# A change to a kernel

A Trainium2 kernel in raw Bass. Each change is traced through the code before it is run; then its result is given, and at the end why.

## The inputs

From the reference program:

~~~python
D_MODEL = 1024
BATCH = 1
SEQ = 128
DEPTH = 2
DEC_BATCH = 1
DEC_SEQ = 256
PAST_LEN = 128
GRID_W = 64
HEAD_DIM = 64
NA_HEADS = 4
NA_WIDTH = NA_HEADS * HEAD_DIM
NA_WIN_ROWS = 8
NA_WIN_COLS = 16
NA_QBLK_COLS = 16
NA_KBLK_COLS = NA_QBLK_COLS + NA_WIN_COLS
SC_WIDTH = 256
DA_HEADS = 4
DA_DIM = 64
DA_QK_WIDTH = 2 * DA_HEADS * DA_DIM
DA_V_WIDTH = DA_HEADS * 2 * DA_DIM
MIX_WIDTH = NA_WIDTH + SC_WIDTH + DA_V_WIDTH
IN_WIDTH = 3 * NA_WIDTH + 3 * SC_WIDTH + 2 * DA_QK_WIDTH + DA_V_WIDTH
IN_SPLITS = (NA_WIDTH, 2 * NA_WIDTH, 3 * NA_WIDTH,
             3 * NA_WIDTH + SC_WIDTH, 3 * NA_WIDTH + 2 * SC_WIDTH, 3 * NA_WIDTH + 3 * SC_WIDTH,
             3 * NA_WIDTH + 3 * SC_WIDTH + DA_QK_WIDTH, 3 * NA_WIDTH + 3 * SC_WIDTH + 2 * DA_QK_WIDTH)
QBLK = 128
ROPE_BASE = 10000.0
N_EXPERTS = 16
N_EXPERT_GROUPS = 4
EXPERTS_PER_GROUP = N_EXPERTS // N_EXPERT_GROUPS
TOP_K = 2
D_EXPERT = 256
DEEPNORM_ALPHA = (2 * DEPTH) ** 0.25
LN_EPS = 1e-5
def setup_inputs(seed: int = 0) -> dict:
    key = jax.random.key(seed)
    def nrm(i, shape, std):
        return jax.random.normal(jax.random.fold_in(key, i), shape, jnp.float32) * std
    D = D_MODEL
    return {
        "x_prompt": nrm(0, (BATCH, SEQ, D), 1.0),
        "x_sample": nrm(1, (DEC_BATCH, DEC_SEQ, D), 1.0),
        "cache_na_k": nrm(2, (DEC_BATCH, DEPTH, PAST_LEN, NA_HEADS, HEAD_DIM), 1.0),
        "cache_na_v": nrm(3, (DEC_BATCH, DEPTH, PAST_LEN, NA_HEADS, HEAD_DIM), 1.0),
        "cache_da_k": nrm(4, (DEC_BATCH, DEPTH, PAST_LEN, 2 * DA_HEADS, DA_DIM), 1.0),
        "cache_da_v": nrm(5, (DEC_BATCH, DEPTH, PAST_LEN, DA_HEADS, 2 * DA_DIM), 1.0),
        "c": nrm(6, (DEC_BATCH, D), 1.0),
        "c_ctx": nrm(7, (D,), 1.0),
        "w_mod": nrm(8, (DEPTH, D, 6 * D), 0.5 * D ** -0.5),
        "b_mod": nrm(9, (DEPTH, 6 * D), 0.02),
        "w_in": nrm(10, (DEPTH, D, IN_WIDTH), D ** -0.5),
        "na_rel_bias": nrm(11, (DEPTH, NA_HEADS, 2 * NA_WIN_ROWS - 1, 2 * NA_WIN_COLS - 1), 0.1),
        "sc_conv_w": nrm(12, (DEPTH, 3, SC_WIDTH), 3 ** -0.5),
        "sc_conv_b": nrm(13, (DEPTH, SC_WIDTH), 0.02),
        "da_lambda": nrm(14, (DEPTH, 4, DA_DIM), 0.1),
        "da_norm_g": 1.0 + nrm(15, (DEPTH, 2 * DA_DIM), 0.02),
        "w_out": nrm(16, (DEPTH, MIX_WIDTH, D), DEEPNORM_BETA * MIX_WIDTH ** -0.5),
        "ln1_g": 1.0 + nrm(17, (DEPTH, D), 0.02),
        "ln1_b": nrm(18, (DEPTH, D), 0.02),
        "w_router": nrm(19, (D, N_EXPERTS), D ** -0.5),
        "b_router": nrm(20, (N_EXPERTS,), 0.01),
        "moe_w1": nrm(21, (DEPTH, N_EXPERTS, D, D_EXPERT), D ** -0.5),
        "moe_w3": nrm(22, (DEPTH, N_EXPERTS, D, D_EXPERT), D ** -0.5),
        "moe_w2": nrm(23, (DEPTH, N_EXPERTS, D_EXPERT, D), DEEPNORM_BETA * D_EXPERT ** -0.5),
        "ln2_g": 1.0 + nrm(24, (DEPTH, D), 0.02),
        "ln2_b": nrm(25, (DEPTH, D), 0.02),
    }
def setup_inputs(seed=0):
    import zlib
    import numpy as np
    out = dict(_drawn_inputs(seed))
    spreads = {}
    factors = {'cache_na_k': 7.546,
     'cache_na_v': 6.631,
     'na_rel_bias': 64.0,
     'sc_conv_b': 30.94,
     'da_lambda': 4.216,
     'da_norm_g': 28.77,
     'b_router': 2.704}
    for name, (base, spread) in spreads.items():
        noise = np.random.default_rng([zlib.crc32(name.encode()), seed]).standard_normal(out[name].shape)
        drawn = base * np.exp(spread * noise) if base else spread * noise
        out[name] = __import__('jax').numpy.asarray(drawn.astype(out[name].dtype))
    for name, factor in factors.items():
        out[name] = (out[name] * factor).astype(out[name].dtype)
    return out
~~~

## The kernel

This version passes the check below. Parts that the changes do not touch are left out, as marked.

~~~python
from contextlib import ExitStack
import numpy as np
import concourse.bass as bass
from concourse import mybir
ALU = mybir.AluOpType
ACT = mybir.ActivationFunctionType
AX = mybir.AxisListType
F32 = mybir.dt.float32
BF16 = mybir.dt.bfloat16
U32 = mybir.dt.uint32
P = 128
D = 1024
KC = D // P
DEPTH = 2
TILES = 3
T = TILES * P
LAT = 2 * P
GRID_W = 64
DA_HEADS = 4
NA_HEADS = 4
DH = 64
E = 16
# ... lines 23 to 25 left out
PAIRS = E // 2
# ... lines 27 to 30 left out
ALPHA = (2 * DEPTH) ** 0.25
EPS = 1e-5
MASKED = -1.0e30
# ... lines 34 to 43 stand in the diff
PIECES = [("dak", 0), ("dak", 1), ("daq", 0), ("daq", 1), ("nak", 0), ("naq", 0),
# ... lines 45 to 47 left out
V_COL = {"dav": 0, "nav": 512}
# ... lines 49 to 52 left out
SLOT_BANK = {"A": 0, "B": 2, "C": 4, "D": 6, "E": 7}
STEPS = [("da", h, t) for h in range(DA_HEADS) for t in range(TILES)] + \
        [("na", h, t) for h in range(NA_HEADS) for t in range(TILES)]
# ... lines 56 to 62 stand in the diff
        for j in range(TILES if piece in V_COL else 2):
            jobs.append((("proj", proj), "BCA"[proj % 3]))
# ... lines 65 to 73 left out
    for i, (kind, h, t) in enumerate(STEPS):
# ... lines 75 to 78 left out
        jobs.append((("probT", i), "D"))
        if t == 0:
            jobs.append((("out", kind, h), "E"))
# ... lines 82 to 90 stand in the diff
        assert name not in plan, name
        plan[name] = (slot, turn[slot])
# ... lines 93 to 102 stand in the diff
        def sb(name, shape, dt=F32):
            return ctx.enter_context(nc.sbuf_tensor(name, shape, dt))
        def sem(name):
            return ctx.enter_context(nc.semaphore(name))
        big = sb("big", [P, RING * ITEM + 2 * TILES * D + 4608])
        ring = big[:, 0:RING * ITEM].rearrange("p (s n) -> p s n", s=RING)
# ... lines 109 to 116 left out
        cache = sb("cache", [P, 1536])
        bias = attn[:, 0:1536].rearrange("p (h s c) -> p h s c", h=NA_HEADS, s=6)
        probs = attn[:, 1536:3840].rearrange("p (b m k) -> p b m k", b=3, m=2)
        probT = attn[:, 3840:4608].rearrange("p (b k t) -> p b k t", b=2, k=3)
        mod2_b = attn[:, 0:4096].rearrange("p (c v d) -> p c v d", c=2, v=2)
# ... lines 122 to 128 stand in the diff
        convp = sb("convp", [P, 2, 4])
        lamv = sb("lamv", [P, 4, 64])
        lamc = sb("lamc", [P, 2])
        lams = sb("lams", [P, 8])
        gain = sb("gain", [P, P])
# ... lines 134 to 137 left out
        condT = sb("condT", [P, KC, 32])
# ... lines 139 to 163 left out
        psum = ctx.enter_context(nc.psum_tensor("psum", [P, 8, 512], F32))
# ... lines 165 to 171 left out
        h2 = shared[:, 0:3072].rearrange("p (t d) -> p t d", t=TILES)
# ... lines 173 to 183 left out
        arrived = [sem(f"arrived{s}") for s in range(RING)]
        ring_free = sem("ring_free")
        full = {s: sem(f"full_{s}") for s in SLOT_BANK}
        free = {s: sem(f"free_{s}") for s in SLOT_BANK}
        dve_done, act_done, pool_done = sem("dve_done"), sem("act_done"), sem("pool_done")
        const_in_s, x_in_s, layer_in_s = sem("const_in"), sem("x_in"), sem("layer_in")
        bmod_in_s = sem("bmod_in")
        ln_in_s = sem("ln_in")
        cond_exp, cond_ready = sem("cond_exp"), sem("cond_ready")
        constb_ready = sem("constb_ready")
        lam_dot, lam_exp = sem("lam_dot"), sem("lam_exp")
# ... lines 195 to 201 stand in the diff
        bias_ready = sem("bias_ready")
        max_ready, prob_ready, av_done = sem("max_ready"), sem("prob_ready"), sem("av_done")
        ms_ready, rms_ready, on_ready, mix_sc = sem("ms_ready"), sem("rms_ready"), sem("on_ready"), sem("mix_sc")
        h2_ready, h2_stored = sem("h2_ready"), sem("h2_stored")
        mask_ready, sel_ready, sidx_ready = sem("mask_ready"), sem("sel_ready"), sem("sidx_ready")
        table_ready = sem("table_ready")
        pair_done = sem("pair_done")
        expert_in = [sem(f"expert_in{q}") for q in range(BUFS)]
        xg_in, gcol_ready = sem("xg_in"), sem("gcol_ready")
        xT_full, xT_ready, up_full, up_exp, hid_ready, hidT_full, hidT_ready, down_full, yo_ready, yo_stored = (
            sem(n) for n in ("xT_full", "xT_ready", "up_full", "up_exp", "hid_ready", "hidT_full", "hidT_ready",
                             "down_full", "yo_ready", "yo_stored"))
        filled = sem("filled")
        silu_step = sem("silu_step")
        pick_in = [sem(f"pick_in{i}") for i in range(6)]
        x_out = sem("x_out")
        def bank(name, n=1):
            b = SLOT_BANK[plan[name][0]]
            return psum[:, b:b + n, :] if n > 1 else psum[:, b, :]
        def claim(eng, L, name):
            slot, turn = plan[name]
            eng.wait_ge(free[slot], L * turns[slot] + turn + 1)
        def produced(ins, name):
            ins.then_inc(full[plan[name][0]], 1)
        def await_product(eng, L, name):
            slot, turn = plan[name]
            eng.wait_ge(full[slot], L * turns[slot] + turn + 1)
        def read_out(ins, name):
            ins.then_inc(free[plan[name][0]], 1)
# ... lines 231 to 236 stand in the diff
                at[0] = 0
                eng.sem_clear(done)
            def link(ins):
                at[0] += 1
# ... lines 241 to 246 stand in the diff
        def stop_here(eng, name):
            eng.sem_inc(passed[name], 1)
# ... lines 249 to 262 stand in the diff
                for r in range(E):
                    q = r % BUFS
                    if r >= BUFS:
                        sp.wait_ge(pair_done, L * PAIRS + ((r - BUFS) // 2 + 2))
# ... lines 267 to 271 left out
                    with sp.Else():
                        sp.sem_inc(expert_in[q], 16)
# ... lines 274 to 280 stand in the diff
                for k in range(n):
# ... lines 282 to 288 stand in the diff
                        ins = pe.matmul(bank(("mod", v))[32 * g:32 * g + 32, 0:256], condT[:, k, :],
                                        w[g][:, k, :], start=(k == 0), stop=(k == KC - 1),
                                        skip_group_check=True)
# ... lines 292 to 297 stand in the diff
                src = kT[:, c, :] if c < 4 else qT[:, c - 4, :]
                ins = pe.matmul(bank(("rope", c))[:, 0:LAT], swap, src[:, P:P + LAT], start=True, stop=True)
                produced(ins, ("rope", c))
            def score(L, i):
                kind, h, t = STEPS[i]
                claim(pe, L, ("score", i))
                if i == 0:
                    pe.wait_ge(roped, L * 8 + 8)
                    await_read(pe, L, "cacheT")
# ... lines 307 to 318 left out
            def values(kind, h, t, kc):
                w, col = (P, P * h) if kind == "da" else (DH, 512 + DH * h)
# ... lines 321 to 325 left out
            def prob_transposes(L, i):
                kind, h, t = STEPS[i]
# ... lines 328 to 330 left out
            def attend(L, i):
                kind, h, t = STEPS[i]
# ... lines 333 to 353 left out
            def out_proj(L, t):
                name = ("y", t)
                if t == 0:
                    for h in range(DA_HEADS):
                        await_read(pe, L, ("mixT", h))
                        await_read(pe, L, ("out", "na", h))
                    pe.wait_ge(mix_sc, 2 * L + 2)
                claim(pe, L, name)
                y = bank(name, 2).rearrange("p a b -> p (a b)")
                for n in range(4):
                    w = item(L, W_OUT0 + n).rearrange("p (k n) -> p k n", k=KC)
                    for k in range(KC):
                        ins = pe.matmul(y[:, 256 * n:256 * n + 256], mix[:, k, t * P:(t + 1) * P], w[:, k, :],
                                        start=(k == 0), stop=(k == KC - 1), skip_group_check=True)
                    if t == 2:
                        ins.then_inc(ring_free, 1)
                if t == 2:
                    pe.drain().then_inc(full[plan[name][0]], 1)
                else:
                    produced(ins, name)
            def router(L, t):
                pe.wait_ge(h2_ready, 3 * L + t + 1)
                claim(pe, L, ("h2T", t))
                transposes(("h2T", t), KC, lambda k: h2[:, t, :].rearrange("p (a k) -> p a k", k=KC)[:, :, k])
                await_read(pe, L, ("h2T", t))
                claim(pe, L, ("logit", t))
                for k in range(KC):
                    ins = pe.matmul(bank(("logit", t))[:, 0:E], hT[:, k, t * P:(t + 1) * P], routw[:, k, :],
                                    start=(k == 0), stop=(k == KC - 1))
                produced(ins, ("logit", t))
            def expert_block(i, w):
# ... lines 385 to 405 left out
                for n in range(2):
                    for k in range(2):
                        for h in range(2):
                            ins = pe.matmul(psC[HALF * h:HALF * h + HALF, 512 * n:512 * n + 512],
                                            hidT[:, k * P + HALF * h:k * P + HALF * h + HALF],
                                            w[h][:, 2 * DE * KC + D * k + 512 * n:2 * DE * KC + D * k + 512 * n + 512],
                                            start=(k == 0), stop=(k == 1), skip_group_check=True)
                ins.then_inc(down_full, 1)
            for s in SLOT_BANK:
# ... lines 415 to 429 stand in the diff
                    transposes(("hT", t), KC, lambda k: xn[:, t, :].rearrange("p (a k) -> p a k", k=KC)[:, :, k])
# ... lines 431 to 433 left out
                for n, (piece, half_n) in enumerate(PIECES):
                    w = item(L, W_IN0 + n).rearrange("p (k n) -> p k n", k=KC)
                    jobs = TILES if piece in V_COL else 2
# ... lines 437 to 464 left out
                for i, (kind, h, t) in enumerate(STEPS):
# ... lines 466 to 471 left out
                    if mixes < DA_HEADS and i == 3 * mixes + 2 + MIX_DELAY:
                        pe.wait_ge(on_ready, 4 * L + mixes + 1)
# ... lines 474 to 485 stand in the diff
                for t in range(TILES):
# ... lines 487 to 503 left out
                with pe.Fori(0, PAIRS // 2) as two:
                    for odd in range(2):
# ... lines 506 to 513 left out
                        pe.drain().then_inc(pair_done, 1)
        @block.scalar
        def _(act):
            restart, link = chain(act, act_done)
            copy = ACT.Copy
            def normalise(L, n, src, dst):
                act.wait_ge(rstd_ready, 12 * L + n + 1)
                act.activation(dst, src, ACT.Identity, scale=lnv[:, n % 3, 1:2],
                               bias=lnv[:, n % 3, 2:3]).then_inc(xn_ready, 1)
# ... lines 523 to 533 stand in the diff
            act.sem_inc(yo_stored, 16)
            act.sem_inc(state_out, 16)
            with act.Fori(0, DEPTH) as L:
                restart()
                for t in range(TILES):
                    normalise(L, t, x[:, t, :], xn[:, t, :])
                    if t == 0:
                        await_product(act, L, "cacheT")
# ... lines 542 to 551 stand in the diff
                for piece, half_n in PIECES:
                    for j in range(TILES if piece in V_COL else 2):
                        name = ("proj", proj)
                        await_product(act, L, name)
                        if piece in V_COL:
                            col = V_COL[piece] + 256 * half_n
# ... lines 558 to 572 left out
                def exps(i):
                    kind, h, t = STEPS[i]
# ... lines 575 to 584 left out
                def probT_out(i):
                    kind, h, t = STEPS[i]
# ... lines 587 to 595 left out
                for i, (kind, h, t) in enumerate(STEPS):
# ... lines 597 to 607 stand in the diff
                        await_product(act, L, name)
                        if kind == "da":
# ... lines 610 to 621 left out
                def h2T_out(t):
                    name = ("h2T", t)
                    await_product(act, L, name)
                    read_out(act.activation(hT[:, :, t * P:(t + 1) * P],
                                            bank(name, 2).rearrange("p a (b q) -> p (a b) q", q=P), copy), name)
                    act.wait_ge(h2_ready, 3 * L + t + 1)
                    act.dma_start(h2_d[t * P:(t + 1) * P, :], h2[:, t, :]).then_inc(h2_stored, 16)
                def logit_exps(t):
# ... lines 630 to 640 stand in the diff
                count = act.value_load(tabu[0:1, T_COUNT:T_COUNT + 1], min_val=1, max_val=BLOCKS)
                with act.Fori(0, count) as j:
# ... lines 643 to 659 left out
            for t in range(TILES):
                act.wait_ge(gained, 6 * (DEPTH - 1) + 3 + t + 2)
                act.dma_start(y_prompt if t == 0 else y_sample[(t - 1) * P:t * P, :], x[:, t, :]).then_inc(x_out, 16)
            act.wait_ge(x_out, 48)
            act.wait_ge(state_out, 64 * DEPTH + 16)
        @block.vector
        def _(dve):
            restart, link = chain(dve, dve_done)
            tt, ts, stt = dve.tensor_tensor, dve.tensor_scalar, dve.scalar_tensor_tensor
            def norm_stats(L, n, src):
                for half_n in range(2):
                    ins = dve.bn_stats(stats[:, n % 3, half_n, :], src[:, 512 * half_n:512 * half_n + 512])
                    link(ins)
# ... lines 673 to 691 stand in the diff
            dve.tensor_copy(constb[:, 3 * P:3 * P + 6], const[:, C_TOK:C_TOK + 6]).then_inc(constb_ready, 1)
            dve.wait_ge(cond_exp, 1)
            link(ts(conds[:, 1, :, :], conds[:, 0, :, :], 1.0, None, ALU.add))
            link(dve.reciprocal(conds[:, 0, :, :], conds[:, 1, :, :]))
# ... lines 696 to 701 stand in the diff
                for t in range(TILES):
                    dve.wait_ge(gained, 6 * L + 1) if t == 0 else None
                    norm_stats(L, t, x[:, t, :])
                dve.wait_ge(layer_in_s, (L + 1) * 16 * 6)
# ... lines 706 to 715 stand in the diff
                    c = min(t, 1)
                    for k in range(KC):
# ... lines 718 to 720 left out
                for c in range(8):
# ... lines 722 to 727 left out
                    tt(src, src, wide[:, 0:LAT], ALU.add).then_inc(roped, 1)
# ... lines 729 to 733 left out
                def row_max(i):
                    kind, h, t = STEPS[i]
# ... lines 736 to 799 left out
                def residual(t, tmp):
                    ins = stt(x[:, t, :], x[:, t, :], ALPHA, tmp, ALU.mult, ALU.add)
# ... lines 802 to 821 stand in the diff
                    return rt[:, n, :].rearrange("p (g j) -> p g j", j=4)
# ... lines 823 to 834 left out
                for t in range(TILES):
                    await_read(dve, L, ("logit", t))
# ... lines 837 to 855 left out
                link(dve.tensor_copy(v16(10), bank("place")[:, 0:TILES * E]))
                tokens = rt[:, 15, 0:E]
                read_out(dve.tensor_copy(tokens, bank("place")[:, TILES * E:TILES * E + E]), "place")
# ... lines 859 to 943 left out
                with dve.Fori(0, count) as j:
                    i = j + first
                    dve.wait_ge(up_exp, i + 1)
                    ts(silu, silu, 1.0, None, ALU.add).then_inc(silu_step, 1)
# ... lines 948 to 950 left out
                    tt(silu, silu, psD[:, 0:DE], ALU.mult).then_inc(silu_step, 1)
# ... lines 952 to 968 stand in the diff
            def rstd(L, n):
                pool.wait_ge(stats_ready, 12 * L + n + 1)
                b = n % 3
                link(pool.tensor_tensor(lnv[:, b, 0:1], mv[:, b, 1:2], half[:, 3:4], ALU.add))
# ... lines 973 to 1006 stand in the diff
                                   .broadcast_to([P, 6 * NA_HEADS, GRID_W]), ALU.add).then_inc(bias_ready, 1)
                with pool.If(L < 1):
                    pool.wait_ge(ln_in_s, 16)
                    pool.dma_start(moe_d.rearrange("(b p) d -> p b d", p=P),
                                   ln_b[:, 0:1, :].broadcast_to([P, BLOCKS, D])).then_inc(filled, 16)
                    pool.wait_ge(filled, 16)
# ... lines 1013 to 1032 stand in the diff
                stop_here(pool, "pool")
                first = pool.value_load(tabu[0:1, T_FIRST:T_FIRST + 1], min_val=1, max_val=BLOCKS * DEPTH + 1)
                count = pool.value_load(tabu[0:1, T_COUNT:T_COUNT + 1], min_val=1, max_val=BLOCKS)
                with pool.Fori(0, count) as j:
                    i = j + first
                    pool.wait_ge(xT_full, i)
                    pool.tensor_copy(gcol[:, :], gidx[:, bass.ds(j, 1)]).then_inc(gcol_ready, 1)
                    pool.wait_ge(gcol_ready, i + 1)
                    stop_here(pool, "pool")
                    pool.indirect_dma_start(xg, None, h2_d[:, :],
                                            bass.IndirectOffsetOnAxis(gcol[:, 0:1], 0)).then_inc(xg_in, 16)
                pool.wait_ge(yo_stored, (first + count) * 16)
                stop_here(pool, "pool")
                for t in range(TILES):
                    for a in range(2):
# ... lines 1048 to 1057 stand in the diff
    c[:, C_ID:C_ID + P] = np.eye(P)
# ... lines 1059 to 1084 left out
def _experts(w1, w3, w2):
    up = np.concatenate([w1.reshape(DEPTH, E, P, KC, DE), w3.reshape(DEPTH, E, P, KC, DE)], axis=4)
# ... lines 1087 to 1106 stand in the diff
    col = np.clip(np.arange(GRID_W)[None, None, :] - p % GRID_W + 15, 0, 30)
    return np.ascontiguousarray(rel[:, :, row, col].transpose(0, 2, 1, 3, 4))
def kernel(x_prompt, x_sample, cache_na_k, cache_na_v, cache_da_k, cache_da_v, c, c_ctx,
# ... lines 1110 to 1115 left out
    cache = np.concatenate([a(cache_da_k)[0].reshape(DEPTH, P, 512), a(cache_na_k)[0].reshape(DEPTH, P, 256),
# ... lines 1117 to 1119 left out
    ins = {
# ... lines 1121 to 1128 left out
        "lambda_init": np.array([[v, 1.0 - v] for v in lam_init], np.float32),
        "da_gain": a(da_norm_g),
# ... lines 1131 to 1137 stand in the diff
    outs = {"y_prompt": (P, D), "y_sample": (LAT, D), "new_na_k": (DEPTH, P, 256), "new_na_v": (DEPTH, P, 256),
            "new_da_k": (DEPTH, P, 512), "new_da_v": (DEPTH, P, 512)}
# ... lines 1140 to 1147 left out
~~~

## The check

Each version is built for the chip and then run in the instruction-level simulator with its race detector on. The run must end, and the outputs must be finite and agree with the reference within bounds. A version can fail by a data race, a semaphore race, a deadlock, NaN or inf, wrong values, a read of memory that it has not written, or a refusal by the build. The simulator fills memory that was never written with NaN and refuses most reads of bytes that still belong to an earlier tile. The race detector takes semaphore waits and drains, with what follows from them, as order. Queue order serves between TensorE's matmuls and transposes, except in the row-tile case below; on another engine it does not order a compute instruction's write after an earlier compute instruction's read, whatever the distance. It also counts as data races, when nothing orders them, two engines on one PSUM bank and 32-partition quadrant, reads included; two matmuls from different row tiles of one tiling mode into one bank and quadrant; and two Pool instructions in which different Q7 cores both read or both write the same 16 partitions, the cores being counted from each operand's start partition. A wait on an engine's compute instruction covers its earlier compute instructions. Most reads of SBUF or PSUM bytes last written under another tensor's name are refused, padding included.

## Change 1, to the kernel above

~~~diff
--- before.py
+++ after.py
@@ -34,10 +34,7 @@
 RING = 8
 ITEM = 2048
 N_MOD = 6
-MODS = [4 * v for v in range(2)] + [20 + 4 * v for v in range(4)]
-W_IN0 = 8
-W_OUT0 = 36
-ITEMS = 40
+W_IN0, MODS0, W_OUT0, NEXT0, ITEMS = 0, 12, 28, 32, 40
 T_FIRST, T_LAST, T_ACTIVE, T_COUNT, T_START, T_BLOCKS, T_WHO = 0, 1, 2, 3, 4, 12, 20
 KCH = {"dak": 0, "nak": 4}
 QCH = {"daq": 0, "naq": 4, "scc": 6, "scx": 8, "scb": 10}
@@ -56,7 +53,7 @@
 N_STEPS = len(STEPS)
 MIX_DELAY = 4
 def psum_plan():
-    jobs = [("cacheT", "A"), (("mod", 0), "D"), (("mod", 1), "E")]
+    jobs = [("cacheT", "A")]
     jobs += [(("hT", t), "BCA"[t]) for t in range(TILES)]
     proj = 0
     for piece, half in PIECES:
@@ -82,9 +79,10 @@
         if mixes < DA_HEADS and i == 3 * mixes + 2 + MIX_DELAY:
             jobs.append((("mixT", mixes), "D"))
             mixes += 1
-    jobs += [(("y", 0), "A"), (("y", 1), "B"), (("h2T", 0), "C"), (("logit", 0), "D"),
-             (("y", 2), "A"), (("h2T", 1), "B"), (("logit", 1), "E"),
-             (("h2T", 2), "C"), (("logit", 2), "D"), ("place", "E")]
+    jobs += [(("y", t), "ABC"[t]) for t in range(TILES)]
+    for t in range(TILES):
+        jobs += [(("h2T", t), "ABC"[t]), (("logit", t), "DED"[t])]
+    jobs.append(("place", "E"))
     jobs.append(("index", "D"))
     turn, plan = {s: 0 for s in SLOT_BANK}, {}
     for name, slot in jobs:
@@ -93,10 +91,10 @@
         turn[slot] += 1
     return plan, turn
 def hybrid_step_kernel(nc, walls, experts_in, x_in, cond_in, cache_in, bias_in, conv_in, lam_in, lamc_in, gain_in,
-                       ln_in, router_in, brouter_in, bmod_in, const_in,
+                       ln_in, router_in, brouter_in, bmod_in, bmod1_in, const_in,
                        y_prompt, y_sample, new_na_k, new_na_v, new_da_k, new_da_v):
     plan, turns = psum_plan()
-    mod_d = nc.dram_tensor("mod_rows", [2, N_MOD, D], F32, kind="Internal").ap()
+    mod_d = nc.dram_tensor("mod_rows", [2, 4, D], F32, kind="Internal").ap()
     h2_d = nc.dram_tensor("h2_rows", [T, D], F32, kind="Internal").ap()
     moe_d = nc.dram_tensor("moe_rows", [BLOCKS * P, D], F32, kind="Internal").ap()
     with ExitStack() as ctx:
@@ -122,7 +120,8 @@
         gate_b = sb("gate_b", [P, 2, D])
         ln_b = sb("ln_b", [P, 2, D])
         wide = sb("wide", [P, 1280])
-        mrow = sb("mrow", [P, N_MOD, 256])
+        mrow = sb("mrow", [P, 4, 256])
+        bmod1 = sb("bmod1", [P, DEPTH, 2, KC])
         modT = sb("modT", [P, 2, 2, KC])
         const = sb("const", [P, N_KEPT])
         constb = sb("constb", [P, 4 * P + 8], BF16)
@@ -195,7 +194,7 @@
         stats_ready, rstd_ready, xn_ready = sem("stats_ready"), sem("rstd_ready"), sem("xn_ready")
         gained = sem("gained")
         mrow_ready, mod_stored = sem("mrow_ready"), sem("mod_stored")
-        mod_loaded = sem("mod_loaded")
+        mod1_full, mod1_ready = sem("mod1_full"), sem("mod1_ready")
         gate1_in, mod2_in, gate2_in = sem("gate1_in"), sem("mod2_in"), sem("gate2_in")
         roped = sem("roped")
         kout_ready, state_out = sem("kout_ready"), sem("state_out")
@@ -231,6 +230,8 @@
         def await_read(eng, L, name):
             slot, turn = plan[name]
             eng.wait_ge(free[slot], L * turns[slot] + turn + 2)
+        def before_last(L):
+            return L.with_bounds(min_val=0, max_val=DEPTH - 2)
         def chain(eng, done):
             at = [0]
             def restart():
@@ -241,6 +242,7 @@
                 ins.then_inc(done, 1)
                 eng.wait_ge(done, at[0])
             return restart, link
+        ps_mod1 = psum[:, 7, 480:512].rearrange("p (v k c) -> p v k c", v=2, c=2)
         psA, psB, psC, psD = (psum[:, 0:2, :].rearrange("p a b -> p (a b)"), psum[:, 2, :],
                               psum[:, 4:6, :].rearrange("p a b -> p (a b)"), psum[:, 6, :])
         passed = {e: sem(f"passed_{e}") for e in ("sp", "pe", "act", "pool")}
@@ -249,14 +251,22 @@
         block = ctx.enter_context(nc.Block())
         @block.sync
         def _(sp):
+            for s in range(RING):
+                sp.dma_start(ring[:, s, :], walls[s]).then_inc(arrived[s], 16)
             with sp.Fori(0, DEPTH) as L:
                 sp.wait_ge(pair_done, L * PAIRS + 1)
-                for s in range(RING):
-                    sp.dma_start(ring[:, s, :], walls[L * ITEMS + s]).then_inc(arrived[s], 16)
-                with sp.Fori(1, ITEMS // RING) as turn:
+                with sp.If(L > 0):
+                    for s in pick_in:
+                        sp.wait_ge(s, L * 16)
+                    stop_here(sp, "sp")
+                def fill(L, turn):
                     for s in range(RING):
-                        sp.wait_ge(ring_free, L * ITEMS + turn * RING + (s - RING + 1))
-                        sp.dma_start(ring[:, s, :], walls[L * ITEMS + turn * RING + s]).then_inc(arrived[s], 16)
+                        sp.wait_ge(ring_free, L * ITEMS + turn * RING + (s + 1))
+                        sp.dma_start(ring[:, s, :], walls[(L * ITEMS + RING) + turn * RING + s]).then_inc(arrived[s], 16)
+                with sp.Fori(0, NEXT0 // RING) as turn:
+                    fill(L, turn)
+                with sp.If(L < DEPTH - 1):
+                    fill(before_last(L), NEXT0 // RING)
                 sp.wait_ge(table_ready, L + 1)
                 stop_here(sp, "sp")
                 active = sp.value_load(tabu[0:1, T_ACTIVE:T_ACTIVE + 1], min_val=1, max_val=E)
@@ -274,7 +284,7 @@
         @block.tensor
         def _(pe):
             def item(L, j):
-                pe.wait_ge(arrived[j % RING], (L * (ITEMS // RING) + (j // RING + 1)) * 16)
+                pe.wait_ge(arrived[j % RING], (L * (ITEMS // RING) + (j // RING + 2)) * 16)
                 return ring[:, j % RING, :]
             def transposes(name, n, src):
                 out = bank(name, 2).rearrange("p a b -> p (a b)") if n > 4 else bank(name)
@@ -282,7 +292,7 @@
                     ins = pe.transpose(out[:, k * P:(k + 1) * P], src(k), ident)
                 produced(ins, name)
             def mod_vector(L, v):
-                w = [item(L, MODS[v] + g).rearrange("p (k n) -> p k n", k=KC) for g in range(4)]
+                w = [item(L, MODS0 + 4 * (v - 2) + g).rearrange("p (k n) -> p k n", k=KC) for g in range(4)]
                 claim(pe, L, ("mod", v))
                 for k in range(KC):
                     for g in range(4):
@@ -292,6 +302,19 @@
                         if k == KC - 1:
                             ins.then_inc(ring_free, 1)
                 pe.drain().then_inc(full[plan[("mod", v)][0]], 1)
+            def first_mods(items):
+                for v in range(2):
+                    for n in range(4):
+                        w = items(4 * v + n).rearrange("p (c k n) -> p c k n", c=2, k=KC)
+                        for c in range(2):
+                            for k in range(KC):
+                                ins = pe.matmul(ps_mod1[:, v, 2 * n + c, :], w[:, c, k, :], condT[:, k, 0:2],
+                                                start=(k == 0), stop=(k == KC - 1), skip_group_check=True)
+                        ins.then_inc(ring_free, 1)
+                pe.drain().then_inc(mod1_full, 1)
+            def first_item(j):
+                pe.wait_ge(arrived[j], 16)
+                return ring[:, j, :]
             def rope(L, c):
                 await_read(pe, L, ("proj", c))
                 claim(pe, L, ("rope", c))
@@ -415,15 +438,14 @@
                 pe.sem_inc(free[s], 1)
             for s in (pair_done, xT_full, up_full, hidT_full, down_full):
                 pe.sem_inc(s, 1)
-            pe.wait_ge(const_in_s, 80)
+            pe.wait_ge(const_in_s, 96)
             pe.wait_ge(cond_ready, 2)
             pe.wait_ge(constb_ready, 4)
+            first_mods(first_item)
             with pe.Fori(0, DEPTH) as L:
                 pe.wait_ge(layer_in_s, (L + 1) * 16 * 6)
                 claim(pe, L, "cacheT")
                 transposes("cacheT", 6, lambda c: cache[:, c * P:(c + 1) * P])
-                for v in range(2):
-                    mod_vector(L, v)
                 for t in range(TILES):
                     pe.wait_ge(xn_ready, 12 * L + t + 1)
                     claim(pe, L, ("hT", t))
@@ -474,12 +496,13 @@
                         claim(pe, L, ("mixT", mixes))
                         transposes(("mixT", mixes), 3, lambda k: on[:, k, :])
                         mixes += 1
-                out_proj(L, 0)
-                out_proj(L, 1)
-                router(L, 0)
-                out_proj(L, 2)
-                router(L, 1)
-                router(L, 2)
+                for t in range(TILES):
+                    out_proj(L, t)
+                for t in range(TILES):
+                    router(L, t)
+                with pe.If(L < DEPTH - 1):
+                    pe.wait_ge(mod1_ready, L + 1)
+                    first_mods(lambda j: item(L, NEXT0 + j))
                 pe.wait_ge(mask_ready, L + 1)
                 claim(pe, L, "place")
                 place = bank("place")
@@ -523,11 +546,12 @@
             for t in range(TILES):
                 act.dma_start(x[:, t, :], x_in[t]).then_inc(x_in_s, 16)
             act.dma_start(condv[:, :, :], cond_in).then_inc(const_in_s, 16)
+            act.dma_start(bmod1[:, :, :, :], bmod1_in).then_inc(const_in_s, 16)
             act.dma_start(const[:, :], const_in[:, 0:N_KEPT]).then_inc(const_in_s, 16)
             act.dma_start(wide[:, 0:2 * P], const_in[:, N_KEPT:N_CONST]).then_inc(const_in_s, 16)
             act.dma_start(routw[:, :, :], router_in).then_inc(const_in_s, 16)
             act.dma_start(broute[:, :], brouter_in.partition_broadcast(P)).then_inc(const_in_s, 16)
-            act.wait_ge(const_in_s, 80)
+            act.wait_ge(const_in_s, 96)
             act.activation(conds[:, 0, :, :], condv[:, :, :], ACT.Exp, scale=-1.0).then_inc(cond_exp, 1)
             for s in (xT_ready, up_exp, hidT_ready, yo_ready):
                 act.sem_inc(s, 1)
@@ -542,10 +566,6 @@
                         read_out(act.activation(kT[:, :, 384:512],
                                                 bank("cacheT", 2).rearrange("p a b -> p (a b)")[:, 0:768]
                                                 .rearrange("p (c t) -> p c t", c=6), copy), "cacheT")
-                        act.wait_ge(mrow_ready, N_MOD * L + 2)
-                        for c in range(2):
-                            act.dma_start(mod_d[c, 0:2, :].rearrange("v (g n) -> g v n", g=4),
-                                          mrow[c:c + 97:32, 0:2, :]).then_inc(mod_stored, 16)
                 act.wait_ge(lam_dot, 2 * L + 2)
                 act.activation(lams[:, 2:4], lams[:, 0:2], ACT.Exp).then_inc(lam_exp, 1)
                 proj = 0
@@ -597,11 +617,10 @@
                     if i + 1 < N_STEPS:
                         exps(i + 1)
                     if kind == "da" and t == 2:
-                        v = 2 + h
-                        act.wait_ge(mrow_ready, N_MOD * L + v + 1)
+                        act.wait_ge(mrow_ready, 4 * L + h + 1)
                         for c in range(2):
-                            act.dma_start(mod_d[c, v, :].rearrange("(g n) -> g n", g=4),
-                                          mrow[c:c + 97:32, v, :]).then_inc(mod_stored, 16)
+                            act.dma_start(mod_d[c, h, :].rearrange("(g n) -> g n", g=4),
+                                          mrow[c:c + 97:32, h, :]).then_inc(mod_stored, 16)
                     probT_out(i)
                     if t == 2:
                         name = ("out", kind, h)
@@ -630,11 +649,22 @@
                     name = ("logit", t)
                     await_product(act, L, name)
                     read_out(act.activation(rt[:, 0, t * E:(t + 1) * E], bank(name)[:, 0:E], ACT.Exp, scale=-1.0), name)
-                for t in range(TILES):
+                def post_norm(t):
                     normalise(L, 3 + 2 * t, x[:, t, :], x[:, t, :])
+                def pre_norm(t):
                     normalise(L, 4 + 2 * t, x[:, t, :], h2[:, t, :])
-                    h2T_out(t)
-                    logit_exps(t)
+                post_norm(0)
+                pre_norm(0)
+                post_norm(1)
+                pre_norm(1)
+                h2T_out(0)
+                post_norm(2)
+                logit_exps(0)
+                h2T_out(1)
+                pre_norm(2)
+                logit_exps(1)
+                h2T_out(2)
+                logit_exps(2)
                 act.wait_ge(table_ready, L + 1)
                 stop_here(act, "act")
                 first = act.value_load(tabu[0:1, T_FIRST:T_FIRST + 1], min_val=1, max_val=BLOCKS * DEPTH + 1)
@@ -673,19 +703,20 @@
                 dve.bn_aggr(mv[:, n % 3, :], stats[:, n % 3, :, :].rearrange("p a b -> p (a b)")).then_inc(stats_ready, 1)
             def mod_out(L, v):
                 name = ("mod", v)
-                if v == 0:
+                if v == 2:
                     dve.wait_ge(bmod_in_s, 64 * (L + 1))
                 await_product(dve, L, name)
-                link(tt(mrow[:, v, :], bank(name)[:, 0:256], mrow[:, v, :], ALU.add))
+                link(tt(mrow[:, v - 2, :], bank(name)[:, 0:256], mrow[:, v - 2, :], ALU.add))
                 dve.sem_inc(free[plan[name][0]], 1)
                 dve.sem_inc(mrow_ready, 1)
             link(dve.memset(tab[:, :], 1.0))
             dve.sem_inc(hid_ready, 1)
+            dve.sem_inc(gained, 1)
             dve.sem_inc(silu_step, 3)
             link(dve.memset(condT[:, :, :], 0.0))
             link(dve.memset(half[:, 0:3], -0.5))
             dve.memset(half[:, 3:4], EPS).then_inc(cond_ready, 1)
-            dve.wait_ge(const_in_s, 80)
+            dve.wait_ge(const_in_s, 96)
             dve.tensor_copy(constb[:, 0:P], wide[:, 0:P]).then_inc(constb_ready, 1)
             dve.memset(constb[:, P:2 * P], 1.0).then_inc(constb_ready, 1)
             dve.tensor_copy(constb[:, 2 * P:3 * P], wide[:, P:2 * P]).then_inc(constb_ready, 1)
@@ -696,6 +727,12 @@
             tt(condT[:, :, 0:2], condv[:, :, :].rearrange("p c k -> p k c"),
                conds[:, 0, :, :].rearrange("p c k -> p k c"), ALU.mult).then_inc(cond_ready, 1)
             dve.wait_ge(constb_ready, 4)
+            def first_mods_out(layer, b):
+                dve.wait_ge(mod1_full, layer + 1)
+                for c in range(2):
+                    ins = tt(modT[:, c, :, :], ps_mod1[:, :, :, c], b, ALU.add)
+                link(ins)
+                ts(modT[:, :, 1, :], modT[:, :, 1, :], 1.0, None, ALU.add).then_inc(mod1_ready, 1)
             dve.wait_ge(x_in_s, 48)
             with dve.Fori(0, DEPTH) as L:
                 restart()
@@ -706,10 +743,9 @@
                 link(tt(wide[:, 0:128].rearrange("p (a b) -> p a b", a=2), lamv[:, 0:3:2, :], lamv[:, 1:4:2, :], ALU.mult))
                 for a in range(2):
                     dve.tensor_reduce(lams[:, a:a + 1], wide[:, 64 * a:64 * a + 64], AX.X, ALU.add).then_inc(lam_dot, 1)
-                mod_out(L, 0)
-                mod_out(L, 1)
-                dve.wait_ge(mod_loaded, (L + 1) * 16 * 4)
-                link(ts(modT[:, :, 1, :], modT[:, :, 1, :], 1.0, None, ALU.add))
+                with dve.If(L < 1):
+                    first_mods_out(0, bmod1[:, 0, :, :])
+                dve.wait_ge(mod1_ready, L + 1)
                 for t in range(TILES):
                     name = ("hT", t)
                     await_product(dve, L, name)
@@ -802,20 +838,36 @@
                     link(ins)
                 dve.wait_ge(gate1_in, 16 * (L + 1))
                 dve.wait_ge(mod2_in, 16 * (L + 1))
-                for t in range(TILES):
+                def gain_bias(t):
+                    link(tt(x[:, t, :], x[:, t, :], ln_b[:, 0, :], ALU.mult))
+                    link(tt(x[:, t, :], x[:, t, :], ln_b[:, 1, :], ALU.add))
+                    dve.sem_inc(gained, 1)
+                def first_residual(t):
                     name = ("y", t)
-                    c = min(t, 1)
                     await_product(dve, L, name)
-                    ins = tt(wide[:, 0:D], bank(name, 2).rearrange("p a b -> p (a b)"), gate_b[:, c, :], ALU.mult)
+                    ins = tt(wide[:, 0:D], bank(name, 2).rearrange("p a b -> p (a b)"), gate_b[:, min(t, 1), :], ALU.mult)
                     read_out(ins, name)
                     await_read(dve, L, name)
                     residual(t, wide[:, 0:D])
                     norm_stats(L, 3 + 2 * t, x[:, t, :])
-                    dve.wait_ge(gained, 6 * L + t + 2)
+                def first_gain(t):
+                    dve.wait_ge(xn_ready, 12 * L + 4 + 2 * t)
+                    gain_bias(t)
                     norm_stats(L, 4 + 2 * t, x[:, t, :])
+                def modulate(t):
                     dve.wait_ge(xn_ready, 12 * L + 5 + 2 * t)
-                    link(stt(h2[:, t, :], mod2_b[:, c, 1, :], 1.0, h2[:, t, :], ALU.add, ALU.mult))
-                    tt(h2[:, t, :], h2[:, t, :], mod2_b[:, c, 0, :], ALU.add).then_inc(h2_ready, 1)
+                    link(stt(h2[:, t, :], mod2_b[:, min(t, 1), 1, :], 1.0, h2[:, t, :], ALU.add, ALU.mult))
+                    tt(h2[:, t, :], h2[:, t, :], mod2_b[:, min(t, 1), 0, :], ALU.add).then_inc(h2_ready, 1)
+                dve.wait_ge(ln_in_s, (2 * L + 1) * 16)
+                first_residual(0)
+                first_gain(0)
+                modulate(0)
+                first_residual(1)
+                first_gain(1)
+                first_residual(2)
+                modulate(1)
+                first_gain(2)
+                modulate(2)
                 def v16(n):
                     return rt[:, n, :]
                 def v44(n):
@@ -952,17 +1004,28 @@
                     dve.wait_ge(silu_step, i * 3 + 3)
                     dve.wait_ge(hidT_full, i)
                     tt(hid, silu, psD[:, DE:2 * DE], ALU.mult).then_inc(hid_ready, 1)
-                dve.wait_ge(gate2_in, 16 * (L + 1))
-                for t in range(TILES):
-                    c = min(t, 1)
+                with dve.If(L < DEPTH - 1):
+                    first_mods_out(L + 1, bmod1[:, bass.ds(before_last(L) + 1, 1), :, :].rearrange("p u v k -> p (u v) k"))
+                def combine(t):
                     a, b = fetched[2 * t], fetched[2 * t + 1]
                     dve.wait_ge(pick_in[2 * t], 16 * (L + 1))
                     dve.wait_ge(pick_in[2 * t + 1], 16 * (L + 1))
                     link(ts(a, a, gates[:, 0, t:t + 1], None, ALU.mult))
                     link(stt(a, b, gates[:, 1, t:t + 1], a, ALU.mult, ALU.add))
-                    link(tt(a, a, gate_b[:, c, :], ALU.mult))
+                    link(tt(a, a, gate_b[:, min(t, 1), :], ALU.mult))
                     residual(t, a)
                     norm_stats(L, 9 + t, x[:, t, :])
+                def second_gain(t):
+                    dve.wait_ge(xn_ready, 12 * L + 10 + t)
+                    gain_bias(t)
+                dve.wait_ge(gate2_in, 16 * (L + 1))
+                dve.wait_ge(ln_in_s, (2 * L + 2) * 16)
+                combine(0)
+                combine(1)
+                second_gain(0)
+                combine(2)
+                second_gain(1)
+                second_gain(2)
         @block.gpsimd
         def _(pool):
             restart, link = chain(pool, pool_done)
@@ -973,34 +1036,26 @@
                 link(pool.tensor_tensor(lnv[:, b, 1:2], lnv[:, b, 0:1], half[:, 0:1], ALU.pow))
                 pool.tensor_scalar(lnv[:, b, 2:3], mv[:, b, 0:1], lnv[:, b, 1:2], -1.0, ALU.mult, ALU.mult)\
                     .then_inc(rstd_ready, 1)
-            def apply_gain(L, n, t):
-                pool.wait_ge(xn_ready, 12 * L + n + 1)
-                link(pool.tensor_tensor(x[:, t, :], x[:, t, :], ln_b[:, 0, :], ALU.mult))
-                pool.tensor_tensor(x[:, t, :], x[:, t, :], ln_b[:, 1, :], ALU.add).then_inc(gained, 1)
+            def layer_loads(l):
+                pool.dma_start(cache[:, :], cache_in[l]).then_inc(layer_in_s, 16)
+                pool.dma_start(convp[:, :, :], conv_in[l]).then_inc(layer_in_s, 16)
+                pool.dma_start(lamv[:, :, :], lam_in[l].partition_broadcast(P)).then_inc(layer_in_s, 16)
+                pool.dma_start(lamc[:, :], lamc_in[l].partition_broadcast(P)).then_inc(layer_in_s, 16)
+                pool.dma_start(gain[:, :], gain_in[l].partition_broadcast(P)).then_inc(layer_in_s, 16)
+                pool.dma_start(bias[:, :, :, :], bias_in[l]).then_inc(layer_in_s, 16)
+                for g in range(4):
+                    pool.dma_start(mrow[32 * g:32 * g + 32, :, :], bmod_in[l, g].partition_broadcast(32)).then_inc(bmod_in_s, 16)
             pool.wait_ge(cond_ready, 1)
-            pool.wait_ge(const_in_s, 80)
-            pool.sem_inc(gained, 1)
+            pool.wait_ge(const_in_s, 96)
+            layer_loads(0)
             pool.sem_inc(gcol_ready, 1)
             with pool.Fori(0, DEPTH) as L:
                 restart()
                 pool.wait_ge(gained, 6 * L + 1)
-                pool.wait_ge(state_out, 64 * L + 16)
-                pool.dma_start(cache[:, :], cache_in[L]).then_inc(layer_in_s, 16)
-                pool.dma_start(convp[:, :, :], conv_in[L]).then_inc(layer_in_s, 16)
-                pool.dma_start(lamv[:, :, :], lam_in[L].partition_broadcast(P)).then_inc(layer_in_s, 16)
-                pool.dma_start(lamc[:, :], lamc_in[L].partition_broadcast(P)).then_inc(layer_in_s, 16)
-                pool.dma_start(gain[:, :], gain_in[L].partition_broadcast(P)).then_inc(layer_in_s, 16)
-                pool.dma_start(bias[:, :, :, :], bias_in[L]).then_inc(layer_in_s, 16)
+                stop_here(pool, "pool")
                 pool.dma_start(ln_b[:, :, :], ln_in[L, 0:2].partition_broadcast(P)).then_inc(ln_in_s, 16)
-                for g in range(4):
-                    pool.dma_start(mrow[32 * g:32 * g + 32, :, :], bmod_in[L, g].partition_broadcast(32)).then_inc(bmod_in_s, 16)
                 for t in range(TILES):
                     rstd(L, t)
-                pool.wait_ge(mod_stored, (L * 10 + 2) * 16)
-                stop_here(pool, "pool")
-                for c in range(2):
-                    for v in range(2):
-                        pool.dma_start(modT[:, c, v, :], mod_d[c, v, :].rearrange("(p k) -> p k", k=KC)).then_inc(mod_loaded, 16)
                 pool.wait_ge(layer_in_s, (L + 1) * 16 * 6)
                 flat = bias[:, :, :, :].rearrange("p h s c -> p (h s) c")
                 pool.tensor_tensor(flat, flat, const[:, C_MASK:C_MASK + GRID_W].rearrange("p (u c) -> p u c", u=1)
@@ -1013,20 +1068,18 @@
                 for h in range(DA_HEADS):
                     pool.wait_ge(ms_ready, 4 * L + h + 1)
                     pool.tensor_tensor(msr[:, 2, :], msr[:, 1, :], half[:, 0:3], ALU.pow).then_inc(rms_ready, 1)
-                pool.wait_ge(mod_stored, (L * 10 + 10) * 16)
+                pool.wait_ge(mod_stored, (L + 1) * 8 * 16)
                 stop_here(pool, "pool")
-                pool.dma_start(gate_b[:, :, :], mod_d[:, 2, :].partition_broadcast(P)).then_inc(gate1_in, 16)
+                pool.dma_start(gate_b[:, :, :], mod_d[:, 0, :].partition_broadcast(P)).then_inc(gate1_in, 16)
                 pool.wait_ge(av_done, N_STEPS * (L + 1))
                 stop_here(pool, "pool")
-                pool.dma_start(mod2_b[:, :, :, :], mod_d[:, 3:5, :].partition_broadcast(P)).then_inc(mod2_in, 16)
-                pool.wait_ge(ln_in_s, (2 * L + 1) * 16)
-                for t in range(TILES):
-                    rstd(L, 3 + 2 * t)
-                    apply_gain(L, 3 + 2 * t, t)
-                    rstd(L, 4 + 2 * t)
+                pool.dma_start(mod2_b[:, :, :, :], mod_d[:, 1:3, :].partition_broadcast(P)).then_inc(mod2_in, 16)
+                for n in range(3, 9):
+                    rstd(L, n)
                 pool.wait_ge(h2_ready, 3 * L + 3)
+                stop_here(pool, "pool")
                 pool.dma_start(ln_b[:, :, :], ln_in[L, 2:4].partition_broadcast(P)).then_inc(ln_in_s, 16)
-                pool.dma_start(gate_b[:, :, :], mod_d[:, 5, :].partition_broadcast(P)).then_inc(gate2_in, 16)
+                pool.dma_start(gate_b[:, :, :], mod_d[:, 3, :].partition_broadcast(P)).then_inc(gate2_in, 16)
                 pool.wait_ge(h2_stored, 16 * 3 * (L + 1))
                 await_read(pool, L, "index")
                 pool.wait_ge(table_ready, L + 1)
@@ -1048,10 +1101,13 @@
                         pool.indirect_dma_start(fetched[2 * t + a], None, moe_d[:, :],
                                                 bass.IndirectOffsetOnAxis(ridx[:, a, t:t + 1], 0))\
                             .then_inc(pick_in[2 * t + a], 16)
-                pool.wait_ge(ln_in_s, (2 * L + 2) * 16)
+                with pool.If(L < DEPTH - 1):
+                    pool.wait_ge(state_out, 64 * (L + 1) + 16)
+                    pool.wait_ge(pair_done, (L + 1) * PAIRS + 1)
+                    stop_here(pool, "pool")
+                    layer_loads(before_last(L) + 1)
                 for t in range(TILES):
                     rstd(L, 9 + t)
-                    apply_gain(L, 9 + t, t)
 def _constants():
     c = np.zeros((P, N_CONST), np.float32)
     p = np.arange(P)
@@ -1087,20 +1143,24 @@
     down = w2.reshape(DEPTH, E, 2, P, D).transpose(0, 1, 3, 2, 4)
     return np.concatenate([up.reshape(DEPTH, E, P, -1), down.reshape(DEPTH, E, P, -1)], axis=3).reshape(DEPTH * E, P, EXPERT)
 def _weights(w_mod, w_in, w_out):
-    walls = np.empty((DEPTH, ITEMS, P, ITEM), np.float32)
+    walls = np.empty((DEPTH * ITEMS, P, ITEM), np.float32)
     for l in range(DEPTH):
-        m = w_mod[l].reshape(P, KC, N_MOD, 4, 256)
-        for v in range(N_MOD):
+        at = RING + l * ITEMS
+        m = w_mod[l].reshape(P, KC, N_MOD, D)
+        for v in range(2):
+            chunks = m[:, :, v].reshape(P, KC, P, 4, 2).transpose(3, 0, 4, 1, 2).reshape(4, P, ITEM)
+            walls[at - RING + 4 * v:at - RING + 4 * v + 4] = chunks
+        for v in range(2, N_MOD):
             for g in range(4):
-                walls[l, MODS[v] + g] = m[:, :, v, g, :].reshape(P, ITEM)
+                walls[at + MODS0 + 4 * (v - 2) + g] = m[:, :, v, 256 * g:256 * g + 256].reshape(P, ITEM)
         wi = w_in[l].reshape(P, KC, -1)
         for n, (piece, half) in enumerate(PIECES):
             col = PIECE_COL[piece] + 256 * half
-            walls[l, W_IN0 + n] = wi[:, :, col:col + 256].reshape(P, ITEM)
+            walls[at + W_IN0 + n] = wi[:, :, col:col + 256].reshape(P, ITEM)
         wo = w_out[l].reshape(KC, P, D)
         for n in range(4):
-            walls[l, W_OUT0 + n] = wo[:, :, 256 * n:256 * n + 256].transpose(1, 0, 2).reshape(P, ITEM)
-    return walls.reshape(DEPTH * ITEMS, P, ITEM)
+            walls[at + W_OUT0 + n] = wo[:, :, 256 * n:256 * n + 256].transpose(1, 0, 2).reshape(P, ITEM)
+    return walls
 def _local_bias(rel):
     p = np.arange(P)[:, None, None]
     row = np.arange(6)[None, :, None] + np.where(p < 64, 5, 4)
@@ -1131,7 +1191,8 @@
         "ln": np.stack([a(ln1_g), a(ln1_b), a(ln2_g), a(ln2_b)], axis=1),
         "w_router": a(w_router).reshape(P, KC, E),
         "b_router": a(b_router),
-        "b_mod": a(b_mod).reshape(DEPTH, N_MOD, 4, 256).transpose(0, 2, 1, 3),
+        "b_mod": a(b_mod).reshape(DEPTH, N_MOD, 4, 256)[:, 2:].transpose(0, 2, 1, 3),
+        "b_mod_first": a(b_mod).reshape(DEPTH, N_MOD, P, KC)[:, :2].transpose(2, 0, 1, 3),
         "constants": _constants(),
     }
     ins = {k: np.ascontiguousarray(v) for k, v in ins.items()}
~~~

### Trace

1. The diff, in order.
 - Constants: ring order becomes W_IN0=0, MODS0=12, W_OUT0=28, NEXT0=32, ITEMS=40; the first eight wall items are layer 0's first mods.
 - `psum_plan`: drops ("mod",0) and ("mod",1); reorders y, h2T, logit.
 - `mod_d` shrinks to four vectors; `mrow` to [P,4,256]; new `bmod1`; semaphores `mod1_full`, `mod1_ready` replace `mod_loaded`.
 - `ps_mod1` = bank 7, columns 480:512, outside the slot scheme.
 - sp: prefill, new `fill`, waits on `pick_in`.
 - pe: `item` offset, `first_mods`, order of out_proj and router.
 - act: 96 count, moved stores, new norm order.
 - dve: `first_mods_out`, gain moved from Pool, new order.
 - pool: `layer_loads` moved early, rstd loops.
 - Host: wall layout, `b_mod` split, `b_mod_first`.

2. Ring counts. Prefill sends walls[0..7], one 16 per `arrived[s]`. Layer L, turn 0..3, sends walls[L*40+8+turn*8+s]; turn 4 (NEXT0//RING=4) sends items 32..39 for L<1 only. `item(0,0)` waits (0+0+2)*16=32: prefill plus turn 0. `item(0,32)` waits (4+2)*16=96: prefill, turns 0..4. `item(1,0)` waits (5+0+2)*16=112: 1+5+1=7 arrivals. Last, `item(1,31)`: (5+3+2)*16=160; 1+5+4=10. These agree.
 `ring_free`: fill waits L*40+turn*8+s+1. Prefill frees 8 in order s, so turn 0 slot s waits s+1: right. Layer 0 frees 40 after the prefill (28 W_IN and mods, 4 W_OUT, 8 next), so at L=1 slot s waits 40+s+1, met once 48 frees include the next-mod item s. Right, given consumption order equals wall order.

3. Does consumption order equal wall order? PIECES take 0..11 (12 pieces; IN_WIDTH 3072/256=12), the mods 12..27 in v=2..5 and out 28..31. The call sites of `mod_vector(2..5)` sit in left-out lines. The old positions were 20+4*(v-2), after W_IN0 8..19, so the order W_IN then mods was already there, shifted by 8. In `out_proj` the frees come at t==2 per n; the next items follow. Each release is on PE in order. Closed on the printed constants.

4. Host walls: `at = 8 + l*40`; layer l first mods at at-8+4v..: for l=1, 40..47. Device item 32..39 at L=0 is walls[8+32..39]=40..47. Array length 80; last written index 8+40+31=79. All 80 rows are written: 0..7, 8..39, 40..47, 48..79.
 Layout: chunks indexed n with [p, c, k, q]: source axes (P,KC,P q,4 n,2 c) transposed (3,0,4,1,2) gives n,p,c,k,q. Output column d = q*8+2n+c, so the matmul yields partition q, index k'=2n+c: modT[q,c,v,k'] matches the old `"(p k) -> p k"` load. `b_mod_first` [P,DEPTH,2,KC] at (p,l,v,k), same split. Correct.

5. `ps_mod1` view: `"p (v k c)"`, v=2, c=2, k=8: 32 columns. Matmul output [128,2], moving condT[:, k, 0:2], stationary w[:,c,k,:] [128,128]. In `first_mods_out`, `modT[:, c, :, :]` is [P,2,8], `ps_mod1[:, :, :, c]` is [P,2,8], and `bmod1[:,0,:,:]` is [P,2,8]. The layer-1 `b` is bmod1[:, ds, :, :] rearranged `"p u v k -> p (u v) k"`, [P,2,8]. A register index layer+1 with before_last bounded to 0 gives 1..1. One PSUM input only, the other in SBUF. Legal.
 Does `start` spoil groups? Each group is 8 matmuls in sequence; a `first_mm` clears the bank's bits but finished groups keep their data.

6. Bank 7 is slot E. Could the use of `ps_mod1` collide with E traffic? Layer 0 prologue: PE writes bank 7 before the loop. DVE waits mod1_full, reads it. The first E job in the loop is now a left-out rope job. PE's first writing of E is ordered after hT results, which need xn: PE writes hT and goes on with proj in B,C,A; kT, rope and score follow DVE's hT copies, and DVE makes these after `wait_ge(mod1_ready, L + 1)`. So E comes after DVE's read.
 In-loop: `first_mods` on PE after router(2). The E jobs before: logit at t=1 is "DED"[1]="E", read by ACT (`logit_exps(1)`). PE issues logit(1) in E, then h2T(2), logit(2), then `wait_ge(mod1_ready, L+1)` and `first_mods` writes bank 7. Does anything order ACT's read of logit 1 in bank 7 before PE's first_mods write? mod1_ready ≥ 1 was met long before. Router(2) waits: `claim` of h2T(2) on slot C, await_read of h2T(2), then claim of logit(2) on D, which waits for the read of logit(0) in D. ACT order is: logit_exps(0), h2T_out(1), pre_norm(2), logit_exps(1), h2T_out(2), logit_exps(2). `await_read(pe, L, ("h2T", 2))` waits on free[C] incremented by ACT's h2T_out(2), which follows logit_exps(1) on ACT. The check states that a wait on an engine's compute instruction covers its earlier compute instructions, so logit(1)'s read is covered. The item waits add nothing needed.

7. After `first_mods`, PE claims "place" in E (wait on logit 1's read) and writes bank 7; DVE reads place, and later `first_mods_out` after the expert loop reads columns 480:512. "place" uses columns up to TILES*E+E=64; `start` clears bits, not data. Does anything else write bank 7 columns 480+ before DVE reads? The expert blocks use psA..psD, banks 0,1,2,4,5,6; psB is bank 2; bank 7 is unused there. "index" is D. PE's next E write at layer 1 follows DVE's hT copies, after `mod1_ready`. DVE reading place in bank 7 versus PE `first_mods`: PE writes place after first_mods, DVE awaits place. Closed.

8. `mod1_ready`: DVE waits 1 at L=0, 2 at L=1. It is incremented once in each first_mods_out: L=0 start gives 1, end of L=0 gives 2. PE wait L+1=1. modT written at the end of layer 0: the earlier reader is DVE's hT modulation. The reader is DVE under `for k in range(KC)`, left out partly, with `await_product(dve,...,hT)`; long before. `link` waits on dve_done in a loop whose `at` counts; the If on layer L<1 breaks the count. `link` does `at[0] += 1` at trace time and `wait_ge(done, at[0])`.

9. Test this: in the body, `with dve.If(L < 1): first_mods_out(0, ...)` contains one `link`. At L=0 the count runs as traced. At L=1 the If is skipped, no increment of dve_done comes, yet every later link waits for a number one larger than the increments. Say the If's link is number n (norm_stats links 1..., the lam tt before). At L=1 dve_done reaches n-1, then the next link, numbered n+1, increments to n and waits n+1: it never comes. The same for the second If `L < DEPTH - 1`, skipped at L=1. Is there an Else that adds? `chain`'s helper lines `at[0] += 1` and `ins.then_inc(done, 1)` are contiguous, the second at the head of the hunk: lines 241-243 are `ins.then_inc(done, 1)`, `eng.wait_ge(done, at[0])`, `return`. No Else appears in the diff around either If.10. Does any link run after the If at layer 1? Printed in the same body: `link(tt(mrow[:, v - 2, :], ...))` in `mod_out`, `link(ins)` in `residual`, links in `gain_bias` and `modulate`. `restart()` clears `dve_done` at the head of each trip, so layer 0's surplus cannot carry over. `dve_done` at layer 1 is short by one from the first If onward; the first such link on DVE waits for an increment that only DVE's own later links would give. DVE stops for ever in layer 1, and PE, ACT and Pool stop behind it. In step 9 the second If is moot at layer 1, since DVE is stuck earlier.

11. Remaining places, briefly. `gained`: DVE adds 1 before the loop, 6 per layer; waits 6L+1 and the final 6+3+t+2 agree. ln_b's second load waits `h2_ready` 3L+3, after DVE's last first gain. `mod_stored` 8 per layer: 8*16 agrees with four heads times two DMAs. `const_in_s` counts six DMAs, 96. layer_loads(1) waits `state_out` and `pair_done`; whether `fetched` lies under `bias` stands in a left-out line.

12. Forecast: layer 0 shows no certain fault in printed lines. The missing increment at layer 1 is met on every schedule, so a hang should be the first failure; an unseen overlap race in layer 0's tail is the only rival.

Verdict before the run: it deadlocks (chance of passing: 4 in 100).

### Result

The version deadlocked.

~~~text
DeadlockException: Deadlock detected!
simulate(): machine quiescent with 44 timeline(s) still parked — deadlock:
  core 0 I-2465: parked on SemWait { wait: SyncWait { sync_type: semaphore, id: 109, ant_name: Some("full_A"), wait_mode: sem_ge_reg, wait_value: None, wait_reg: Some("Activation_tmp_2462") }, receive_overhead_ns: 8 }
  core 0 I-3133: parked on SemWait { wait: SyncWait { sync_type: semaphore, id: 119, ant_name: Some("dve_done"), wait_mode: sem_ge_imm, wait_value: Some(9), wait_reg: None }, receive_overhead_ns: 7 }
  core 0 I-4094: parked on SemWait { wait: SyncWait { sync_type: semaphore, id: 150, ant_name: Some("ms_ready"), wait_mode: sem_ge_reg, wait_value: None, wait_reg: Some("Pool_tmp_4091") }, receive_overhead_ns: 35 }
  core 0 I-4322: parked on SemWait { wait: SyncWait { sync_type: semaphore, id: 108, ant_name: Some("ring_free"), wait_mode: sem_ge_reg, wait_value: None, wait_reg: Some("SP_tmp_116") }, receive_overhead_ns: 0 }
  core 0 I-894: parked on SemWait { wait: SyncWait { sync_type: semaphore, id: 118, ant_name: Some("free_E"), wait_mode: sem_ge_reg, wait_value: None, wait_reg: Some("PE_tmp_891") }, receive_overhead_ns: 29 }
[cut]
~~~

## Trying a fix

Step 9 found it. `I-3133` is DVE at `dve_done` 9 in layer 1: six statistics links and one lambda link give 7, the skipped `If` holds 8, so the next link reaches only 8. The same conditional link before `combine` needs mending; `mod1_ready` can order both.

~~~diff
--- before.py
+++ after.py
@@ -502,5 +502,5 @@
                     router(L, t)
                 with pe.If(L < DEPTH - 1):
-                    pe.wait_ge(mod1_ready, L + 1)
+                    pe.wait_ge(mod1_ready, 2 * L + 2)
                     first_mods(lambda j: item(L, NEXT0 + j))
                 pe.wait_ge(mask_ready, L + 1)
@@ -732,5 +732,6 @@
                 for c in range(2):
                     ins = tt(modT[:, c, :, :], ps_mod1[:, :, :, c], b, ALU.add)
-                link(ins)
+                ins.then_inc(mod1_ready, 1)
+                dve.wait_ge(mod1_ready, layer * 2 + 1)
                 ts(modT[:, :, 1, :], modT[:, :, 1, :], 1.0, None, ALU.add).then_inc(mod1_ready, 1)
             dve.wait_ge(x_in_s, 48)
@@ -746,5 +747,5 @@
                 with dve.If(L < 1):
                     first_mods_out(0, bmod1[:, 0, :, :])
-                dve.wait_ge(mod1_ready, L + 1)
+                dve.wait_ge(mod1_ready, 2 * L + 2)
                 for t in range(TILES):
                     name = ("hT", t)
~~~

No conditional block then contains a link, so `dve_done` counts alike in both layers. `mod1_ready` gains two per modulation, making the DVE waits 1 and 2, then 3 and 4; PE waits for 2. The wait between the addition and the increment by one remains. The new risk is a miscount; a larger one is a race hidden by the deadlock, likely around the early `layer_loads` into `bias`, whose neighbours stand in left-out lines. Chance of passing: 76 in 100.

The patched version passed the check.

The run confirms that no other failure stood behind the hang: the race that the forecast feared around the early `layer_loads` was not reported. The patch cures the fault, since the addition inside the If no longer counts on `dve_done`; the wait between the addition and the increment by one stays, on `mod1_ready`. It gives up no overlap and no part of the change. Both Ifs share `first_mods_out`, so no second place is left among the printed lines. The patched version was not run on a chip.

## Why change 1 failed

The rule comes from the code of `chain`: `link` does `at[0] += 1` while the body is written, whether or not the instruction runs, but `dve_done` rises only when it runs. A numbered link that a trip skips therefore leaves that trip's later links waiting for a count that is too high, unless the skipped path raises `dve_done` by as much. Before the change the printed DVE links of this part, in `mod_out` and around `modT`, stood in the loop body outside any If. A chip would hang too, since the wait can never be met; not run.

The trace in hindsight. The forecast was right, by the right cause. Steps 8 to 10 decided it, and they hold.

The runs leave step 12's rival without support: the patch changes only the semaphore and its counts in the tail of layer 0, and the patched version passed with no overlap race reported. Step 3 rested on left-out call sites of `mod_vector`, step 6 partly on left-out E jobs, and step 11 left open whether `fetched` lies under `bias`. The run of the patched version reported no fault at any of these.

To carry over. When a helper numbers its waits while the program is written, check whether a change puts a call to it inside a runtime If: a skipped branch leaves every later numbered wait of that trip short by its increments, unless the other path makes them up.
